# A change to a kernel

A Trainium2 kernel in raw Bass for eight cores. Each change is traced through the code before it is run; then its result is given, and at the end why.

## The inputs

From the reference program:

~~~python
D_MODEL = 1024
BATCH = 4
SEQ = 4096
DEPTH = 1
N_META = 16
CONV_WIDTH = D_MODEL
CONV_KERNEL = 31
POOL_WIDTH = D_MODEL
POOL_WINDOWS = (2, 4, 8, 16)
N_POOL_GROUPS = len(POOL_WINDOWS)
POOL_GROUP_DIM = POOL_WIDTH // N_POOL_GROUPS
N_BRANCHES = 2
D_FF = int(math.ceil(8 * D_MODEL / 3 / 256) * 256)
D_IN = 2 * CONV_WIDTH + POOL_WIDTH + N_BRANCHES * D_MODEL
RMS_EPS = 1e-6
LN_EPS = 1e-5
kernel_name = "hybrid_conv_pool_gated_encoder_block"
def setup_inputs(seed: int = 0) -> dict:
    key = jax.random.key(seed)
    ks = jax.random.split(key, 24)
    f32 = jnp.float32
    L, D = DEPTH, D_MODEL
    def nrm(k, shape, fan_in):
        return jax.random.normal(k, shape, f32) * (fan_in ** -0.5)
    def gain(k, shape):
        return 1.0 + 0.05 * jax.random.normal(k, shape, f32)
    return {
        "x": jax.random.normal(ks[0], (BATCH, SEQ, D), f32),
        "meta_tokens": jax.random.normal(ks[1], (N_META, D), f32),
        "g_mix": gain(ks[2], (L, D)),
        "w_in": nrm(ks[3], (L, D, D_IN), D),
        "b_gate": 0.02 * jax.random.normal(ks[4], (L, N_BRANCHES * D), f32),
        "w_dw": nrm(ks[5], (L, CONV_KERNEL, CONV_WIDTH), CONV_KERNEL),
        "b_dw": 0.02 * jax.random.normal(ks[6], (L, CONV_WIDTH), f32),
        "ln_g": gain(ks[7], (L, CONV_WIDTH)),
        "ln_b": 0.02 * jax.random.normal(ks[8], (L, CONV_WIDTH), f32),
        "w_conv_out": nrm(ks[9], (L, CONV_WIDTH, D), CONV_WIDTH),
        "w_pool": nrm(ks[10], (L, N_POOL_GROUPS, POOL_GROUP_DIM, POOL_GROUP_DIM), POOL_GROUP_DIM),
        "pool_scale": gain(ks[11], (L, POOL_WIDTH)),
        "w_pool_out": nrm(ks[12], (L, POOL_WIDTH, D), POOL_WIDTH),
        "w_o": nrm(ks[13], (L, D, D), D),
        "g_ffn": gain(ks[14], (L, D)),
        "w_ffn_gate": nrm(ks[15], (L, D, D_FF), D),
        "w_ffn_up": nrm(ks[16], (L, D, D_FF), D),
        "w_ffn_down": nrm(ks[17], (L, D_FF, D), D_FF),
        "g_final": gain(ks[18], (D,)),
    }
~~~

## The kernel

This version passes the check below. Parts that the changes do not touch are left out, as marked.

~~~python
import collections
import numpy as np
import concourse.bass as bass
import concourse.mybir as mybir
from concourse.bass_utils import run_bass_kernel_spmd
F32 = mybir.dt.float32
BF16 = mybir.dt.bfloat16
ALU = mybir.AluOpType
AF = mybir.ActivationFunctionType
D = 1024
KC = 8
SEQ = 4096
BATCH = 4
NMETA = 16
DFF = 2816
NFC = DFF // 128
NCORES = 8
TOK = 2048
TT = 512
NB = TOK // TT
# ... lines 21 to 23 left out
EXT = NPC * PW
# ... lines 25 to 31 left out
NSLOT = 9
NZT = 21
PIECES = ((0, 256), (256, 256), (512, 256), (768, 416), (1184, 448), (1632, 448))
NX = len(PIECES)
RW = TOK // 2 + 12
# ... lines 37 to 42 stand in the diff
PC_COLS = 96
START = """q00 q01 q03 q02 a00 a01 a02 a03 S0 q11 n00 q10 n01 a10 q12 q13 a11 a12 t00 a13 t02 S1 t01 q23 n10 t03
q21 q22 n11 t04 q20 t12 a21 a20 t15 t05 a22 a23 t10 S2 q33 q30 q31 t11 q32 n20 t13 n21 a30 t14 t16 t06 t21 t22 t23
# ... lines 46 to 52 left out
class Plan:
    def __init__(self):
        self.order = []
# ... lines 56 to 67 left out
    def put(self, *name):
        self.order.append(name)
    def pump(self, n):
        for _ in range(n):
# ... lines 72 to 91 left out
    def weight_names(self):
        w = self.weights
        w += [f"pool{c}" for c in range(KC)]
        for c in range(KC):
            w += [f"val{c}", f"gate{c}"]
        w += ["gA0", "gA1", "gB0", "wpl0", "wpl1", "wpl2", "wpl3", "po0", "po1", "gB1"]
        w += [f"po{n}" for n in range(2, KC - 1)]
        w += ["gA2", "co0", "gB2", "co1"]
# ... lines 100 to 107 stand in the diff
            if self.nld < len(self.weights):
                self.put("ld", self.nld)
                self.nld += 1
    def release(self, *names):
        for n in names:
            self.freed.append(n)
            self.load()
# ... lines 115 to 187 left out
        self.ztile("po7")
# ... lines 189 to 251 left out
    def gate(self, n, c, b):
        self.ztile((n, c, b))
        self.put(n, c, b)
# ... lines 255 to 264 left out
    def fold(self, g):
# ... lines 266 to 268 left out
        if g < 3:
            self.release(f"wpl{g}", f"po{2 * g}", f"po{2 * g + 1}")
        else:
            self.zfree.append((self.z["po7"], ("fold", 3, 1, 1)))
# ... lines 273 to 318 stand in the diff
        k = name[0]
        if k == "t":
            return [(name, [f"pool{name[2]}"])]
# ... lines 322 to 329 left out
            return [(name, [f"wpl{g}", f"po{2 * g}", f"po{2 * g + 1}"])]
        if k == "lnst":
            return [(("lm", name[1]), []), (("lq", name[1]), [])]
# ... lines 333 to 339 stand in the diff
    def count(self):
        self.nth = {}
        kinds = collections.Counter()
        self.tile, self.bank, self.before, self.final = {}, {}, {}, {}
        had = {}
        ring = 0
        for name in self.order:
            kinds[name[0]] += 1
            self.nth[name] = kinds[name[0]]
            for key, weights in self.tiles_of(name):
# ... lines 350 to 356 stand in the diff
                had[ring % 6] = key
                ring += 1
# ... lines 359 to 366 left out
class Queue:
    def __init__(self, engine):
        self.engine = engine
        self.passed = {}
    def wait_ge(self, sem, value):
        if value > self.passed.get(id(sem), 0):
            self.passed[id(sem)] = value
            self.engine.wait_ge(sem, value)
def build_nc():
    nc = bass.Bass("TRN2", target_bir_lowering=False)
    plan = Plan()
    nth, tile, z = plan.nth, plan.tile, plan.z
    def din(name, shape, dt=F32):
        return nc.dram_tensor(name, list(shape), dt, kind="ExternalInput")
# ... lines 381 to 387 left out
    w_fg = din("w_ffn_gate", [NFC, 128, 1024])
    w_fu = din("w_ffn_up", [NFC, 128, 1024])
# ... lines 390 to 394 left out
    out_d = nc.dram_tensor("out", [NB, 128, KC * TT], F32, kind="ExternalOutput")
# ... lines 396 to 398 left out
    top = nc.sbuf_top
    cur = [(nc.sbuf_base + 63) // 64 * 64]
    def at(name, shape, dt, off):
        t = nc.alloc_sbuf_tensor_at(name, list(shape), dt, offset=off)
        assert off + int(np.prod(shape[1:])) * mybir.dt.size(dt) <= top, (name, off, top)
        return t
# ... lines 405 to 411 left out
    pc = alloc("pc_s", [128, PC_COLS], F32)
    ones = alloc("ones_s", [128, 128], F32)
    invc = alloc("invc_s", [128, 32], F32)
# ... lines 415 to 418 left out
    oA = reserve(KC * EXT * 2)
    oB = reserve(KC * EXT * 4)
    oM = reserve(KC * TOK * 2)
    oW = reserve(16384)
    oS = reserve(NSLOT * 2048)
    oZ = reserve(NZT * 2048)
# ... lines 425 to 437 left out
    pmask = at("pmask_s", [128, 128], F32, oW + 8192)
# ... lines 439 to 447 left out
    aT = [at(f"aT{i}", [128, 2, HE], BF16, oZ + 24064 + i * EXT * 2) for i in range(2)]
    s12 = [at(f"s{i + 1}", [128, S_W], F32, oZ + 32384 + i * S_W * 4) for i in range(2)]
    zt = [at(f"zt{i}", [128, TT], F32, oZ + i * 2048) for i in range(NZT)]
    po7 = at("po7t", [128, 1024], BF16, oZ + z["po7"] * 2048)
# ... lines 452 to 472 stand in the diff
    d_rep = [sem(f"d_rep{i}") for i in range(6)]
    d_rg = [[sem(f"d_rg{h}_{c}") for c in range(KC)] for h in range(2)]
    d_xr = [sem(f"d_xr{b}") for b in range(NB)]
# ... lines 476 to 490 stand in the diff
    def par(ap):
        return ap.rearrange("p (e x) -> p e x", e=2)
    def alt(ap):
        return ap.rearrange("p (x e) -> p e x", e=2)
    def w(name, k):
        return (po7 if name == "po7" else slot[plan.slot[name]])[:, k * 128:(k + 1) * 128]
    def wps(g, km):
        return slot[plan.slot[f"wpl{g}"]][:, km * 512:km * 512 + 256]
    def bank(key):
        if key in (("lm", 0), ("lq", 0)):
            return ps[6 if key[0] == "lm" else 7]
        return ps[plan.bank[key]]
# ... lines 503 to 524 left out
    def far(h):
        return [g for g in range(NG) if (g % 3 if h else g % 2)]
# ... lines 527 to 534 stand in the diff
            return a_psb, nth[key]
        if k == "gt":
            return a_sg, nth[("vg",) + key[1:]]
# ... lines 538 to 547 left out
        if k == "fold":
            return (v_weff, (nth[key] + 1) // 2) if key[3] else (a_weff, (nth[key] + 1) // 2)
        if k == "lm":
            return a_ln, 4
        if k == "lq":
# ... lines 553 to 558 stand in the diff
            return v_f, nth[("gu",) + key[1:]]
        if k == "fd":
            return v_h2, nth[key]
# ... lines 562 to 579 left out
    def tensor(e):
        q = Queue(e)
        def empty(key):
            if plan.before[key] is not None:
                s, v = freed(plan.before[key])
                q.wait_ge(s, v)
        def loaded(name):
            if name == "po7":
                q.wait_ge(d_po7, 16)
            else:
                q.wait_ge(d_slot[plan.slot[name]], plan.loads[name])
# ... lines 591 to 599 left out
        for t in plan.order:
# ... lines 601 to 658 left out
            elif k == "lnst":
                h = t[1]
                tok = slice(h * TT, (h + 1) * TT)
# ... lines 662 to 667 left out
            elif k == "fold":
# ... lines 669 to 671 left out
                q.wait_ge(g_wps, 2 * (g + 1))
# ... lines 673 to 676 left out
            elif k == "wo":
# ... lines 678 to 680 left out
                def pair(i):
                    q.wait_ge(v_merge, 2 * nth["C", i, b])
                    return w(f"wo{c}", i), mrg[i][b]
                chain_of(bank(t)[:], pair)
            elif k == "rs":
# ... lines 686 to 708 stand in the diff
                n = t[1]
                m = FD_PARTS[n][2]
                if n < 4:
                    q.wait_ge(v_sumo, sumo(n, 7))
# ... lines 713 to 727 stand in the diff
        def act(out, in_, func, bias=None, scale=1.0):
            if bias is None:
                return e.activation(out=out, in_=in_, func=func, scale=scale)
            return e.activation(out=out, in_=in_, func=func, scale=scale, bias=bias)
        q.wait_ge(v_const, 3)
        act(warm[:], e_rms, AF.Ln, bias=e_rms)
        for t in plan.order:
            k = t[0]
            if k == "q":
                _, p, h = t
                if p > 0 or h < 2:
                    o, n = PIECES[p]
                    q.wait_ge(d_x[p], 16)
                    act(sqx[:, 2 * h:2 * h + 2, o:o + n], xb[p][:, 2 * h:2 * h + 2, :], AF.Square).then_inc(a_sqx, 1)
            elif k == "S":
                p = t[1]
                st = ps[6][:, 0:PIECES[p][1]]
# ... lines 745 to 761 left out
            elif k == "cv":
                _, g, h = t
                tok = slice(h * TT, (h + 1) * TT)
# ... lines 765 to 771 left out
            elif k in "AB":
# ... lines 773 to 777 left out
                col = c + (KC if k == "B" else 0)
# ... lines 779 to 782 left out
                    q.wait_ge(t_done, max(tile[t], tile["lq", 1]))
                    q.wait_ge(a_ln, 8)
                    act(weff[:, 2 * g + ki, 0:512], bank(t)[:], AF.Copy).then_inc(a_weff, 1)
            elif k == "lnst":
                h = t[1]
                tok = slice(h * TT, (h + 1) * TT)
                q.wait_ge(t_done, tile["lq", h])
                act(acc_q[:, tok], bank(("lm", h))[:], AF.Square).then_inc(a_ln, 1)
                act(zt[z["mean", h]][:], bank(("lm", h))[:], AF.Copy).then_inc(a_ln, 1)
            elif k == "lnr":
                h = t[1]
                tok = slice(h * TT, (h + 1) * TT)
# ... lines 795 to 798 left out
            elif k == "si":
                _, h, c = t
                q.wait_ge(v_ln, ln_at(h, 2 * c + 1))
                for g in (2 * c, 2 * c + 1):
                    act(actX[g][h], d_sb[g][:, h * TT:(h + 1) * TT], AF.Silu, bias=pc[:, PC_LNB + g:PC_LNB + g + 1],
                        scale=pc[:, PC_LNG + g:PC_LNG + g + 1]).then_inc(a_silu, 1)
            elif k == "wo":
                _, b, c = t
                q.wait_ge(v_h1, nth[t])
                if c == 0:
                    if b > 1:
                        q.wait_ge(t_done, tile["rs", b - 2])
                    out = ac1[b % 2]
                else:
                    if c > 3:
                        q.wait_ge(g_sumh, sumh(b, c - 3))
                    elif b > 0:
                        q.wait_ge(g_sumh, sumh(b - 1, {1: 7, 2: 5, 3: 6}[c]))
                    out = sq1[c % 3]
                act(out[:], h1b[b][:, c, :], AF.Square).then_inc(a_sqh, 1)
# ... lines 819 to 837 stand in the diff
                q.wait_ge(v_h2, nth[t])
# ... lines 839 to 851 stand in the diff
                m = FD_PARTS[n][2]
                q.wait_ge(t_done, tile[t])
                if n < 4:
                    if n > 0:
                        q.wait_ge(d_r[0], 16 * n)
                    act(rq[0][:, 0:m // 4], ps[6][:, 0:m // 4], AF.Ln, bias=e_rms).then_inc(a_rso, 1)
                    q.wait_ge(a_rso, 2 * n + 1)
# ... lines 859 to 868 stand in the diff
                    m = FD_PARTS[n][2]
                    q.wait_ge(d_r[1], 16 * (n + 1))
                    if n > 0:
                        q.wait_ge(v_out, KC * n)
                    act(ps[7][:, 0:m], rb[:, 0:m], AF.Copy).then_inc(a_take, 1)
    def vector(e):
        q = Queue(e)
        def tt(out, a, b, op):
            return e.tensor_tensor(out=out, in0=a, in1=b, op=op)
        def stt(out, a, s, b, op0, op1):
            return e.scalar_tensor_tensor(out=out, in0=a, scalar=s, in1=b, op0=op0, op1=op1)
        e.memset(ones[:], 1.0 / D).then_inc(v_const, 1)
        e.memset(eps[:, 0:1], RMS_EPS).then_inc(v_const, 1)
        e.memset(eps[:, 1:2], LN_EPS).then_inc(v_const, 1)
# ... lines 883 to 918 left out
        for t in plan.order:
# ... lines 920 to 974 left out
            elif k == "lnst":
                h = t[1]
                tok = slice(h * TT, (h + 1) * TT)
                q.wait_ge(t_done, tile["lq", h])
# ... lines 979 to 1003 left out
                    q.wait_ge(t_done, max(tile[t], tile["lq", 1]))
# ... lines 1005 to 1013 left out
            elif k == "C":
                _, c, b = t
                za, zb = zt[z["A", c, b]][:], zt[z["B", c, b]][:]
                q.wait_ge(t_done, tile[t])
                q.wait_ge(a_tanh, TANH["A", c, b])
                stt(za, za, 1.0, bank(t)[:], ALU.add, ALU.mult).then_inc(v_merge, 1)
                q.wait_ge(v_pool, nth["P", c, b])
                q.wait_ge(v_merge, 2 * nth[t] - 1)
                tt(mrg[c][b], za, zb, ALU.add).then_inc(v_merge, 1)
            elif k == "wo":
                _, b, c = t
                h = h1b[b][:, c, :]
                q.wait_ge(t_done, tile[t])
                q.wait_ge(d_xr[b], 16)
                stt(h, bank(t)[:], 0.5, h, ALU.mult, ALU.add).then_inc(v_h1, 1)
            elif k == "vn":
# ... lines 1030 to 1045 stand in the diff
                x = h2b[b % 3][:, c, o:o + m]
                q.wait_ge(t_done, tile[t])
# ... lines 1048 to 1062 stand in the diff
    def gpsimd(e):
        q = Queue(e)
        source = {}
        for c in range(KC):
            source |= {f"pool{c}": w_in.ap()[16 + c], f"val{c}": w_in.ap()[c], f"gate{c}": w_in.ap()[8 + c],
                       f"gA{c}": w_in.ap()[24 + c], f"gB{c}": w_in.ap()[32 + c], f"po{c}": w_po.ap()[c],
# ... lines 1069 to 1076 stand in the diff
                p = t[1]
                if p:
                    o, n = PIECES[p]
                    e.dma_start(out=xb[p][:].rearrange("p k t -> p (k t)"),
                                in_=xp_d.ap()[:, KC * o:KC * (o + n)]).then_inc(d_x[p], 16)
            elif k == "ld":
                name = plan.weights[t[1]]
                s = plan.slot[name]
                if t[1] >= NSLOT:
                    q.wait_ge(t_done, plan.final[plan.freed[t[1] - NSLOT]])
                    q.wait_ge(d_slot[s], plan.loads[name] - 16)
                e.dma_start(out=(slotf if name[:3] == "wpl" else slot)[s][:], in_=source[name]).then_inc(d_slot[s], 16)
# ... lines 1089 to 1111 left out
            elif k == "po7":
                q.wait_ge(v_acc, 30)
                e.dma_start(out=po7[:], in_=w_po.ap()[7]).then_inc(d_po7, 16)
            elif k == "sub":
                _, h, g = t
                d = d_sb[g][:, h * TT:(h + 1) * TT]
                q.wait_ge(a_ln, 2 * h + 2)
                e.tensor_tensor(out=d, in0=d, in1=zt[z["mean", h]][:], op=ALU.subtract).then_inc(g_sub, 1)
            elif k == "xr":
                b = t[1]
                if b == 0:
                    q.wait_ge(t_done, tile["P", 7, 3])
                    e.dma_start(out=h1b[0][:].rearrange("p k t -> p (k t)"), in_=xr_d.ap()[0]).then_inc(d_xr[0], 16)
            elif k == "wo":
                _, b, c = t
                if c > 0:
                    a = ac1[b % 2][:]
# ... lines 1129 to 1139 stand in the diff
        e.dma_start(out=xb[0][:].rearrange("p k t -> p (k t)"), in_=xp_d.ap()[:, 0:KC * PIECES[0][1]]).then_inc(d_x[0], 16)
        e.dma_start(out=pc[:], in_=pc_d.ap()).then_inc(d_pc, 16)
        e.dma_start(out=invc[:], in_=ic_d.ap()).then_inc(d_invc, 16)
        for t in plan.order:
            k = t[0]
            if k == "setup":
                q.wait_ge(v_u, KC * NX)
                e.dma_start(out=pmask[:], in_=pm_d.ap()).then_inc(d_pmask, 16)
            elif k == "im":
# ... lines 1149 to 1151 left out
                if c == 1:
                    q.wait_ge(v_win, max(windows(6), windows(7)))
# ... lines 1154 to 1165 left out
            elif k == "si":
                _, h, c = t
                q.wait_ge(a_silu, 2 * nth[t])
# ... lines 1169 to 1171 left out
            elif k == "xr":
                b = t[1]
                if b == 1:
                    q.wait_ge(d_slot[plan.slot["wo7"]], plan.loads["wo7"])
                if b:
                    q.wait_ge(t_done, tile["P", 7, 3])
                    if b == 2:
                        q.wait_ge(v_merge, 2 * nth["C", 7, 3])
                    e.dma_start(out=h1b[b][:].rearrange("p k t -> p (k t)"), in_=xr_d.ap()[b]).then_inc(d_xr[b], 16)
# ... lines 1181 to 1194 stand in the diff
                m = FD_PARTS[n][2]
                if n < 4:
                    q.wait_ge(a_rso, 2 * n + 2)
                    e.dma_start(out=r_d.ap()[n:n + 1, 0:m].rearrange("o (j m) -> (o j) m", j=4),
                                in_=rq[1][0::32, 0:m // 4]).then_inc(d_r[0], 16)
                    q.wait_ge(d_r[0], 16 * (n + 1))
                    if n > 0:
                        q.wait_ge(a_take, n)
                    e.dma_start(out=rb[:, 0:m], in_=bass.AP(r_d, n * TT, [[0, 128], [1, m]])).then_inc(d_r[1], 16)
            elif k == "on":
                n = t[1]
# ... lines 1206 to 1218 stand in the diff
        block.vector(vector)
        block.gpsimd(gpsimd)
        block.sync(sync)
# ... lines 1222 to 1225 left out
def _host_inputs(inputs):
# ... lines 1227 to 1233 left out
    pc = np.zeros((128, PC_COLS), f32)
    bg = arr("b_gate")
    for col, v in ((PC_BGA, bg[:D]), (PC_BGB, bg[D:]), (PC_PSC, arr("pool_scale")), (PC_GMIX, arr("g_mix")),
                   (PC_GFFN, arr("g_ffn")), (PC_GFIN, np.asarray(inputs["g_final"], f32))):
        pc[:, col:col + 8] = fm(v)
    for col, v in ((PC_BDW, arr("b_dw")), (PC_LNG, arr("ln_g")), (PC_LNB, arr("ln_b"))):
# ... lines 1240 to 1247 left out
    pmask = np.zeros((128, 128), f32)
# ... lines 1249 to 1265 left out
    for core in range(NCORES):
# ... lines 1267 to 1273 left out
        invc = np.zeros((128, 32), f32)
# ... lines 1275 to 1303 left out
    for core in range(NCORES):
# ... lines 1305 to 1307 left out
~~~

## The check

Each version is built for the chip and then run in the instruction-level simulator with its race detector on. The run must end, and the outputs must be finite and agree with the reference within bounds. A version can fail by a data race, a semaphore race, a deadlock, NaN or inf, wrong values, a read of memory that it has not written, or a refusal by the build. The simulator fills memory that was never written with NaN and refuses most reads of bytes that still belong to an earlier tile.

## Change 1, to the kernel above

~~~diff
--- before.py
+++ after.py
@@ -37,6 +37,12 @@
 RWP = 1040
 HALVES = ((0, 1024), (1024, 1024))
 S_W = 1040
+NJP = NFC // 2
+PRODUCTS = ("M3", "M2", "M1", "M6", "M5", "M4", "M7")
+PBANK = {"M3": 0, "M5": 0, "M2": 1, "M4": 1, "M1": 2, "M7": 2, "M6": 3}
+BLOCK = {0: (0, 1), 1: (1, 0), 2: (0, 0), 3: (1, 1)}
+ADDED = ("M5", "M4", "M7")
+SUMS = ("M2", "M1", "M6", "M5", "M7")
 FD_PARTS = ((0, 0, TT), (1, 0, TT), (2, 0, TT), (3, 0, 256), (3, 256, 256))
 (PC_BGA, PC_BGB, PC_PSC, PC_GMIX, PC_GFFN, PC_GFIN) = range(0, 48, 8)
 PC_BDW, PC_LNG, PC_LNB = 48, 64, 80
@@ -100,8 +106,6 @@
         for c in range(3, KC):
             w += [f"gA{c}", f"gB{c}", f"co{c - 1}"]
         w += ["co7"] + [f"wo{c}" for c in range(KC)]
-        for j in range(NFC):
-            w += [f"fg{j}", f"fu{j}"]
         self.nld = 0
     def load(self, n=1):
         for _ in range(n):
@@ -273,46 +277,82 @@
             self.release("wpl3", "po6")
         self.pump(2)
     def stage_ffn(self):
+        self.put("lg", 0)
         for b in range(NB):
             for c in range(KC):
                 self.put("wo", b, c)
-                if b == NB - 1:
-                    self.release(f"wo{c}")
-                if b > 1:
-                    self.put("vn", b - 2, c)
-                if c == KC - 1 and b > 0:
+                if b in (1, 2) and 0 < c < 6:
+                    self.put("sm", 0, "gu"[b - 1], SUMS[c - 1])
+                if b > 0 and c == 2:
                     self.put("rs", b - 1)
+                if b > 0 and c > 3:
+                    self.put("vn", b - 1, 2 * c - 8)
+                    self.put("vn", b - 1, 2 * c - 7)
+            if b == 1:
+                self.put("vs", 0, "M4")
+            if b == 2:
+                self.put("vs", 0, "M3")
+                self.put("vs", 0, "M1")
+        self.put("lg", 1)
+        for jp in range(NJP):
+            if jp + 2 < NJP:
+                self.put("lg", jp + 2)
+            if jp + 1 < NJP:
+                for kind in "gu":
+                    for m in SUMS:
+                        self.put("sm", jp + 1, kind, m)
+            if jp == NJP - 2:
+                self.put("wfd", 0)
+            if jp == 0:
+                self.put("gu", 0, 0)
+                self.put("rs", 3)
+                self.put("vs", 1, "M4")
+                for c in range(3):
+                    self.put("vn", 3, c)
+                self.put("gu", 0, 1)
+                for c in range(3, 7):
+                    self.put("vn", 3, c)
+                self.put("gu", 1, 0)
+                self.put("vn", 3, 7)
+                self.put("vs", 1, "M3")
+                self.put("vs", 1, "M1")
+                self.put("gu", 1, 1)
+                self.put("vs", 1, "M6")
+                self.put("vs", 1, "M7")
+                self.put("st", "g", 0, 1)
+                self.put("vs", 0, "M6")
+                self.put("vs", 0, "M7")
+                self.put("st", "u", 0, 1)
+                continue
+            for i in range(2):
+                self.put("st", "g", jp, i)
+                self.put("st", "u", jp, i)
+                if jp == NJP - 1 and i == 0:
+                    for c in range(1, 6):
+                        self.put("wfd", c)
+        self.put("h2", 0)
+        self.put("h2", 1)
+        self.put("wfd", 6)
+        self.put("wfd", 7)
         for c in range(KC):
-            self.put("vn", 2, c)
-        for j in range(2):
-            for b in range(2):
-                self.put("gu", j, b)
-        self.put("rs", 3)
-        for c in range(KC):
-            self.put("vn", 3, c)
-        self.put("gu", 0, 2)
-        self.put("gu", 1, 2)
-        self.put("gu", 0, 3)
-        self.release("fg0", "fu0")
-        self.put("gu", 1, 3)
-        self.release("fg1", "fu1")
-        for j in range(2, NFC):
-            for b in range(NB):
-                self.put("gu", j, b)
-            self.release(f"fg{j}", f"fu{j}")
-            if j < 2 + KC:
-                self.put("wfd", j - 2)
-        for b in range(3):
-            self.put("h2", b)
-        for n in range(len(FD_PARTS)):
+            self.put("fd", 0, c)
+            self.put("fd", 1, c)
+            if c == 4:
+                self.put("h2", 2)
+        for n in range(2, len(FD_PARTS)):
             for c in range(KC):
                 self.put("fd", n, c)
-                if c == 1 and n > 0:
+                if n == 2:
+                    if c in (1, 3):
+                        self.put("sp", c // 2)
+                    if c in (3, 5):
+                        self.put("on", c // 2 - 1)
+                    if c == 3:
+                        self.put("h2", 3)
+                elif c == 1:
                     self.put("sp", n - 1)
-                if c == (4 if n == 4 else 3) and n > 0:
+                elif c == n:
                     self.put("on", n - 1)
-                    if n == 1:
-                        self.put("h2", 3)
         self.put("sp", 4)
         self.put("on", 4)
     def tiles_of(self, name):
@@ -333,7 +373,9 @@
         if k == "wo":
             return [(name, [f"wo{name[2]}"])]
         if k == "gu":
-            return [(("fg",) + name[1:], [f"fg{name[1]}"]), (("fu",) + name[1:], [f"fu{name[1]}"])]
+            return [(("fg",) + name[1:], []), (("fu",) + name[1:], [])]
+        if k == "st":
+            return [(name + (m,), []) for m in PRODUCTS]
         if k in ("S", "cv", "P", "rs", "fd", "sp"):
             return [(name, [])]
         return []
@@ -350,7 +392,14 @@
                 self.tile[key] = len(self.tile) + 1
                 for w in weights:
                     self.final[w] = self.tile[key]
-                if key[0] in ("S", "rs", "sp") or key in (("lm", 0), ("lq", 0)):
+                if key[0] in ("S", "sp") or key in (("lm", 0), ("lq", 0)):
+                    continue
+                if key[0] in ("rs", "st"):
+                    b = 6 if key[0] == "rs" else 4 * (key[1] == "u") + PBANK[key[4]]
+                    self.bank[key] = b
+                    if key[-1] not in ("M5", "M4", "M7"):
+                        self.before[key] = had.get(b)
+                    had[b] = key
                     continue
                 self.bank[key] = ring % 6
                 self.before[key] = had.get(ring % 6)
@@ -452,21 +501,33 @@
     h1b = [at(f"h1b{i}", [128, KC, TT], F32, o) for i, o in enumerate((oM, oM + 16384, oZ + 16384, oW))]
     sq1 = [at(f"sq1_{i}", [128, TT], F32, oZ + i * 2048) for i in range(3)]
     ac1 = [at(f"ac1_{i}", [128, TT], F32, oZ + 6144 + i * 2048) for i in range(2)]
-    sgf = [at(f"sgf{i}", [128, TT], F32, oZ + 10240 + i * 2048) for i in range(3)]
-    vT = at("vT", [128, KC, TOK], BF16, oA)
-    foff = [oM + i * 4096 for i in range(8)] + [oW + i * 4096 for i in range(4)] + \
-           [oB + i * 4096 for i in range(10)]
+    rsd = at("rsd", [128, TT], F32, oZ + 14336)
+    voff = [{m: oA + 4096 * n for n, m in enumerate(("M2", "M7", "M6", "M5", "M1", "M3", "M4"))},
+            {"M2": oM, "M7": oM + 4096} | {m: oB + 8192 + 4096 * n for n, m in enumerate(("M6", "M5", "M1", "M3", "M4"))}]
+    vf = [{m: at(f"v{i}{m}", [128, 4, TT], BF16, o) for m, o in voff[i].items()} for i in range(2)]
+    vb = [[[vf[i]["M2"], vf[i]["M6"]], [vf[i]["M7"], vf[i]["M5"]]] for i in range(2)]
+    raw = [[at(f"fw{r}_{n}", [128, 1024], BF16, o) for n, o in enumerate(offs)] for r, offs in enumerate((
+        (oA + 28672, oA + 30720, oZ + 10240, oZ + 12288), [oS + 2048 * n for n in range(4)],
+        [oS + 2048 * n for n in range(4, 8)]))]
+    wsum = [{k: {m: at(f"ws{r}{k}{m}", [128, 512], BF16, o + 5120 * (k == "u") + 1024 * n) for n, m in enumerate(SUMS)}
+             for k in "gu"} for r, o in enumerate((oZ + 32768, oZ))]
+    sgf = [at(f"sgf{i}", [128, TT], F32, oM + 8192 + i * 2048) for i in range(4)]
+    c_m3, c_e, c_m1, c_12 = (at(n, [128, TT], F32, oM + 24576 + i * 2048) for i, n in enumerate(("c_m3", "c_e", "c_m1", "c_12")))
+    foff = [oM + 16384, oM + 20480, oB, oB + 4096] + [oB + 28672 + i * 4096 for i in range(9)] + \
+           [oZ + 16384 + i * 4096 for i in range(4)] + [oW + i * 4096 for i in range(4)] + [oA + 28672]
     fT = [at(f"fT{j}", [128, TOK], BF16, foff[j]) for j in range(NFC)]
     FDB = NFC * 128 * 2
-    fdoff = [oB + 40960 + i * FDB for i in range(4)] + [oZ + 16384 + i * FDB for i in range(4)]
-    rq = [at(f"rq{i}", [128, 128], F32, oZ + 38912 + i * 512) for i in range(2)]
-    rb = at("rb", [128, TT], F32, oZ + 38912 + 1024)
+    fdoff = [oS + 8192] + [oA + i * FDB for i in range(5)] + [oM + 24576, oZ + 32768]
     wfd = [at(f"wfd{c}", [128, NFC, 128], BF16, fdoff[c]) for c in range(KC)]
-    h2b = [at(f"h2b{i}", [128, KC, TT], F32, o) for i, o in enumerate((oA, oA + 16384, oS))]
+    rb = at("rb", [128, TT], F32, oZ + 32768 + FDB)
+    rq = [at(f"rq{i}", [128, 128], F32, oZ + 32768 + FDB + 2048 + i * 512) for i in range(2)]
+    sqo = [at(f"sqo{i}", [128, TT], F32, oS + i * 2048) for i in range(3)]
+    aco = [at(f"aco{i}", [128, TT], F32, oS + 8192 + FDB + i * 2048) for i in range(2)]
+    h2b = [at(f"h2b{i}", [128, KC, TT], F32, o) for i, o in enumerate((oM, oB + 8192, oZ))]
     ps = [nc.alloc_psum_tensor(f"ps{i}", [128, 512], F32) for i in range(8)]
     sem = nc.alloc_semaphore
     d_x = [sem(f"d_x{i}") for i in range(NX)]
-    d_pc, d_invc, d_pmask, d_po7, d_out = (sem(f"d_{n}") for n in ("pc", "invc", "pmask", "po7", "out"))
+    d_pc, d_invc, d_pmask, d_po7 = (sem(f"d_{n}") for n in ("pc", "invc", "pmask", "po7"))
     d_slot = [sem(f"d_slot{i}") for i in range(NSLOT)]
     d_cw = [sem(f"d_cw{i}") for i in range(4)]
     d_ad = [sem(f"d_ad{i}") for i in range(4)]
@@ -476,15 +537,17 @@
     d_h1 = [sem(f"d_h1{b}") for b in range(NB)]
     d_fd = [sem(f"d_fd{c}") for c in range(KC)]
     d_h2 = [sem(f"d_h2{i}") for i in range(3)]
+    d_fw = [[sem(f"d_fw{r}_{n}") for n in range(4)] for r in range(3)]
+    d_out = [sem(f"d_out{n}") for n in range(len(FD_PARTS))]
     d_r = [sem("d_rstore"), sem("d_rload")]
     t_done = sem("t_done")
-    a_sqx, a_rstd, a_psb, a_sg, a_conv, a_tanh, a_ln, a_silu, a_weff, a_sqh, a_rsh, a_gate, a_sqo, a_rso, a_take = (
+    a_sqx, a_rstd, a_psb, a_sg, a_conv, a_tanh, a_ln, a_silu, a_weff, a_sqh, a_rsh, a_gate, a_sqo, a_rso, a_take, a_copy = (
         sem(f"a_{n}") for n in ("sqx", "rstd", "psb", "sg", "conv", "tanh", "ln", "silu", "weff", "sqh", "rsh", "gate",
-                                "sqo", "rso", "take"))
-    v_const, v_sqx, v_u, v_hb, v_win, v_a, v_acc, v_ln, v_weff, v_pool, v_merge, v_h1, v_v, v_f, v_h2, v_sumo, v_out = (
+                                "sqo", "rso", "take", "copy"))
+    v_const, v_sqx, v_u, v_hb, v_win, v_a, v_acc, v_ln, v_weff, v_pool, v_merge, v_h1, v_v, v_f, v_h2, v_sumo, v_out, v_vs, v_st = (
         sem(f"v_{n}") for n in ("const", "sqx", "u", "hb", "win", "a", "acc", "ln", "weff", "pool", "merge", "h1", "v",
-                                "f", "h2", "sumo", "out"))
-    g_sub, g_wps, g_sumh = (sem(f"g_{n}") for n in ("sub", "wps", "sumh"))
+                                "f", "h2", "sumo", "out", "vs", "st"))
+    g_sub, g_wps, g_sumh, g_ws = (sem(f"g_{n}") for n in ("sub", "wps", "sumh", "ws"))
     e_rms, e_ln = eps[:, 0:1], eps[:, 1:2]
     def pcc(col, c):
         return pc[:, col + c:col + c + 1]
@@ -527,8 +590,20 @@
     LN_ALL = max(ln_at(1, g) for g in range(NG))
     def sumh(b, c):
         return 7 * b + c
+    SUMO = {}
+    for t in plan.order:
+        if t[0] == "fd":
+            SUMO[nth[t]] = SUMO.get(nth[t] - 1, 0) + (t[2] > 0 and t[1:] != (4, KC - 1))
     def sumo(n, c):
-        return 7 * n + c
+        return SUMO[nth["fd", n, c]]
+    GROUP = {}
+    for t in plan.order:
+        if t[0] == "st":
+            GROUP[t] = len([x for x in GROUP if x[1] == t[1]])
+    def gated(t, block):
+        return 4 + 4 * GROUP[t] + ((0, 1), (1, 1), (1, 0), (0, 0)).index(block) + 1
+    def product(t, block):
+        return 4 + 4 * GROUP[t] + ((1, 1), (0, 1), (1, 0), (0, 0)).index(block) + 1
     def freed(key):
         k = key[0]
         if k == "t":
@@ -553,6 +628,11 @@
             return v_ln, 2
         if k == "wo":
             return v_h1, nth[key]
+        if k == "rs":
+            return a_rsh, 2 * nth[key]
+        if k == "st":
+            block = BLOCK[PBANK[key[4]]]
+            return (a_gate, gated(key[:4], block)) if key[1] == "g" else (v_f, product(key[:4], block))
         if k == "fg":
             return a_gate, nth[("gu",) + key[1:]]
         if k == "fu":
@@ -686,23 +766,52 @@
                 n = t[1]
                 q.wait_ge(g_sumh, sumh(n, 7))
                 q.wait_ge(v_ln, LN_ALL)
-                q.wait_ge(a_rsh, max(2 * n - 1, 0))
+                q.wait_ge(a_rsh, 2 * n)
                 chain(ps[6][:], [(ones[:], ac1[n % 2][:])])
             elif k == "gu":
                 _, j, b = t
-                tok = slice(b * TT, (b + 1) * TT)
-                for key, name in ((("fg", j, b), f"fg{j}"), (("fu", j, b), f"fu{j}")):
-                    loaded(name)
+                for key, n in ((("fg", j, b), j), (("fu", j, b), 2 + j)):
+                    q.wait_ge(d_fw[0][n], 16)
                     empty(key)
                     def pair(i):
-                        q.wait_ge(v_v, KC * b + i + 1)
-                        return w(name, i), vT[:, i, tok]
+                        q.wait_ge(v_v, nth["vn", b, i])
+                        return raw[0][n][:, i * 128:(i + 1) * 128], vb[0][i // 4][b][:, i % 4, :]
                     chain_of(bank(key)[:], pair)
+            elif k == "st":
+                _, kind, jp, i = t
+                n = 2 * (kind == "u")
+                turn = 3 * (nth[t] - 1)
+                for m in PRODUCTS:
+                    if m in ("M3", "M4"):
+                        r = m == "M4"
+                        q.wait_ge(d_fw[jp % 3][n + r], 16 * (jp // 3 + 1))
+                        wt = raw[jp % 3][n + r][:, 512 * r:512 * r + 512]
+                    else:
+                        q.wait_ge(g_ws, nth["sm", jp, kind, m])
+                        wt = wsum[jp % 2][kind][m][:]
+                    if m in ("M2", "M5"):
+                        q.wait_ge(v_v, max(nth["vn", 2 * i + (m == "M5"), x] for x in range(KC)))
+                    else:
+                        q.wait_ge(v_vs, nth["vs", i, m])
+                    if m == "M5":
+                        q.wait_ge(a_copy, turn + 1)
+                    elif m == "M4":
+                        q.wait_ge(v_st, 5 * (nth[t] - 1) + 1)
+                    elif m == "M7":
+                        q.wait_ge(a_copy, turn + 2)
+                    else:
+                        empty(t + (m,))
+                    out = bank(t + (m,))[:]
+                    for x in range(4):
+                        mm = e.matmul(out, lhsT=wt[:, x * 128:(x + 1) * 128], rhs=vf[i][m][:, x, :],
+                                      start=x == 0 and m not in ADDED, stop=x == 3,
+                                      skip_group_check=m in ADDED)
+                    mm.then_inc(t_done, 1)
             elif k == "fd":
                 _, n, c = t
                 b, o, m = FD_PARTS[n]
                 q.wait_ge(d_fd[c], 16)
-                q.wait_ge(v_f, nth["gu", NFC - 1, b])
+                q.wait_ge(v_f, 4 * NFC)
                 empty(t)
                 chain(bank(t)[:, 0:m], [(wfd[c][:, j, :], fT[j][:, b * TT + o:b * TT + o + m]) for j in range(NFC)])
             elif k == "sp":
@@ -713,15 +822,15 @@
                     q.wait_ge(a_rso, max(2 * n - 1, 0))
                     for j in range(4):
                         i = e.matmul(ps[6][32 * j:32 * j + 32, 0:m // 4], lhsT=ones[:, 0:32],
-                                     rhs=ac1[n % 2][:, j * m // 4:(j + 1) * m // 4], start=True, stop=True,
+                                     rhs=aco[n % 2][:, j * m // 4:(j + 1) * m // 4], start=True, stop=True,
                                      tile_position=(0, 32 * j))
                     i.then_inc(t_done, 1)
                 else:
                     q.wait_ge(a_rso, 2 * n - 1)
                     q.wait_ge(v_sumo, sumo(n, 6))
-                    e.matmul(ps[6][:, 0:m], lhsT=ones[:], rhs=ac1[n % 2][:, 0:m], start=True, stop=False)
+                    e.matmul(ps[6][:, 0:m], lhsT=ones[:], rhs=aco[n % 2][:, 0:m], start=True, stop=False)
                     q.wait_ge(a_sqo, KC * len(FD_PARTS))
-                    e.matmul(ps[6][:, 0:m], lhsT=ones[:], rhs=sq1[(KC - 1) % 3][:, 0:m], start=False,
+                    e.matmul(ps[6][:, 0:m], lhsT=ones[:], rhs=sqo[(KC * len(FD_PARTS) - 1) % 3][:, 0:m], start=False,
                              stop=True).then_inc(t_done, 1)
     def scalar(e):
         q = Queue(e)
@@ -819,19 +928,38 @@
             elif k == "rs":
                 n = t[1]
                 q.wait_ge(t_done, tile[t])
-                q.wait_ge(g_sumh, sumh(min(n + 1, NB - 1), 6))
-                act(sq1[0][:], ps[6][:], AF.Ln, bias=e_rms).then_inc(a_rsh, 1)
+                act(ps[6][:], ps[6][:], AF.Ln, bias=e_rms).then_inc(a_rsh, 1)
                 q.wait_ge(a_rsh, 2 * n + 1)
                 if n > 0:
-                    q.wait_ge(v_v, KC * n)
-                act(ps[7][:], sq1[0][:], AF.Exp, scale=-0.5).then_inc(a_rsh, 1)
+                    q.wait_ge(v_v, nth["vn", n - 1, KC - 1])
+                act(rsd[:], ps[6][:], AF.Exp, scale=-0.5).then_inc(a_rsh, 1)
             elif k == "gu":
                 _, j, b = t
                 key = ("fg", j, b)
                 q.wait_ge(t_done, tile[key])
-                if nth[t] > 3:
-                    q.wait_ge(v_f, nth[t] - 3)
-                act(sgf[(nth[t] - 1) % 3][:], bank(key)[:], AF.Silu).then_inc(a_gate, 1)
+                q.wait_ge(d_h1[0], 16)
+                act(sgf[nth[t] - 1][:], bank(key)[:], AF.Silu).then_inc(a_gate, 1)
+            elif k == "st":
+                n = nth[t] - 1
+                base = 4 * (t[1] == "u")
+                q.wait_ge(d_h1[1], 16)
+                q.wait_ge(t_done, tile[t + ("M3",)])
+                q.wait_ge(v_st, 5 * n)
+                act(c_m3[:], ps[base][:], AF.Copy).then_inc(a_copy, 1)
+                q.wait_ge(v_st, 5 * n + 2)
+                act(c_m1[:], ps[base + 2][:], AF.Copy).then_inc(a_copy, 1)
+                q.wait_ge(t_done, tile[t + ("M5",)])
+                act(c_12[:], ps[base][:], AF.Copy).then_inc(a_copy, 1)
+                if t[1] == "g":
+                    for block, b in (((0, 1), 0), ((1, 1), 3), ((1, 0), 1), ((0, 0), 2)):
+                        if b == 3:
+                            q.wait_ge(v_st, 5 * n + 3)
+                        elif b == 1:
+                            q.wait_ge(v_st, 5 * n + 4)
+                        elif b == 2:
+                            q.wait_ge(v_st, 5 * n + 5)
+                        q.wait_ge(v_f, product(t, block) - 4)
+                        act(sgf[b][:], ps[b][:], AF.Silu).then_inc(a_gate, 1)
             elif k == "fd":
                 _, n, c = t
                 b, o, m = FD_PARTS[n]
@@ -839,13 +967,11 @@
                 if c == 0:
                     if n > 1:
                         q.wait_ge(t_done, tile["sp", n - 2])
-                    out = ac1[n % 2]
+                    out = aco[n % 2]
                 else:
-                    if c > 3:
-                        q.wait_ge(v_sumo, sumo(n, c - 3))
-                    elif n > 0:
-                        q.wait_ge(v_sumo, sumo(n - 1, {1: 7, 2: 5, 3: 6}[c]))
-                    out = sq1[c % 3]
+                    if nth[t] > 3:
+                        q.wait_ge(v_sumo, SUMO[nth[t] - 3])
+                    out = sqo[(nth[t] - 1) % 3]
                 act(out[:, 0:m], h2b[b % 3][:, c, o:o + m], AF.Square).then_inc(a_sqo, 1)
             elif k == "sp":
                 n = t[1]
@@ -859,10 +985,10 @@
                     act(rq[1][:, 0:m // 4], rq[0][:, 0:m // 4], AF.Exp, scale=-0.5).then_inc(a_rso, 1)
                 else:
                     q.wait_ge(v_sumo, sumo(n, 6))
-                    act(sq1[0][:, 0:m], ps[6][:, 0:m], AF.Ln, bias=e_rms).then_inc(a_rso, 1)
+                    act(sqo[1][:, 0:m], ps[6][:, 0:m], AF.Ln, bias=e_rms).then_inc(a_rso, 1)
                     q.wait_ge(a_rso, 2 * n + 1)
                     q.wait_ge(v_out, KC * n)
-                    act(ps[7][:, 0:m], sq1[0][:, 0:m], AF.Exp, scale=-0.5).then_inc(a_take, 1)
+                    act(ps[7][:, 0:m], sqo[1][:, 0:m], AF.Exp, scale=-0.5).then_inc(a_take, 1)
             elif k == "on":
                 n = t[1]
                 if n < 4:
@@ -1030,16 +1156,70 @@
                 _, b, c = t
                 q.wait_ge(a_rsh, 2 * (b + 1))
                 q.wait_ge(v_h1, nth["wo", b, c])
-                stt(vT[:, c, b * TT:(b + 1) * TT], h1b[b][:, c, :], pcc(PC_GFFN, c), ps[7][:], ALU.mult,
+                if b == 2:
+                    q.wait_ge(d_h1[0], 16)
+                elif b == 3:
+                    q.wait_ge(t_done, tile["wo", 3, KC - 1])
+                stt(vb[b // 2][c // 4][b % 2][:, c % 4, :], h1b[b][:, c, :], pcc(PC_GFFN, c), rsd[:], ALU.mult,
                     ALU.mult).then_inc(v_v, 1)
+            elif k == "vs":
+                _, i, m = t
+                (b11, b12), (b21, b22) = vb[i]
+                a, b, op = {"M1": (b11, b22, ALU.add), "M3": (b12, b22, ALU.subtract), "M4": (b21, b11, ALU.subtract),
+                            "M6": (b12, b11, ALU.add), "M7": (b21, b22, ALU.add)}[m]
+                q.wait_ge(v_v, nth["vn", 2 * i + (m != "M4"), KC - 1])
+                if m in ("M6", "M7"):
+                    q.wait_ge(v_vs, nth["vs", i, "M3" if m == "M6" else "M4"])
+                    if i == 0:
+                        q.wait_ge(t_done, tile["fu", 1, 1])
+                elif i == 1:
+                    q.wait_ge(t_done, tile["wo", 3, KC - 1])
+                tt(vf[i][m][:], a[:], b[:], op).then_inc(v_vs, 1)
             elif k == "gu":
                 _, j, b = t
                 key = ("fu", j, b)
                 q.wait_ge(t_done, tile[key])
                 q.wait_ge(a_gate, nth[t])
-                if j < 12:
-                    q.wait_ge(d_h1[(0, 1, 3)[j // 4]], 16)
-                tt(fT[j][:, b * TT:(b + 1) * TT], bank(key)[:], sgf[(nth[t] - 1) % 3][:], ALU.mult).then_inc(v_f, 1)
+                q.wait_ge(d_h1[1], 16)
+                tt(fT[j][:, b * TT:(b + 1) * TT], bank(key)[:], sgf[nth[t] - 1][:], ALU.mult).then_inc(v_f, 1)
+            elif k == "st":
+                _, kind, jp, i = t
+                n = 5 * (nth[t] - 1)
+                base = 4 * (kind == "u")
+                p12, p21, p11, p22 = (ps[base + x][:] for x in range(4))
+                def gate(bk, row, col):
+                    j = 2 * jp + row
+                    o = (2 * i + col) * TT
+                    g = ("st", "g", jp, i)
+                    q.wait_ge(a_gate, gated(g, (row, col)))
+                    if 13 <= j < NFC - 1:
+                        q.wait_ge(d_h1[2 if j < 17 else 3], 16)
+                    tt(fT[j][:, o:o + TT], ps[4 + bk][:], sgf[bk][:], ALU.mult).then_inc(v_f, 1)
+                q.wait_ge(a_copy, 3 * (nth[t] - 1) + 1)
+                q.wait_ge(t_done, tile[t + ("M2",)])
+                tt(c_e[:], c_m3[:], p21, ALU.subtract).then_inc(v_st, 1)
+                q.wait_ge(t_done, tile[t + ("M1",)])
+                q.wait_ge(v_st, n + 1)
+                tt(p11, p11, c_e[:], ALU.add).then_inc(v_st, 1)
+                q.wait_ge(a_copy, 3 * (nth[t] - 1) + 2)
+                q.wait_ge(t_done, tile[t + ("M6",)])
+                tt(p22, p22, c_m1[:], ALU.add).then_inc(v_st, 1)
+                if kind == "u":
+                    q.wait_ge(v_st, n + 3)
+                    gate(3, 1, 1)
+                    q.wait_ge(a_copy, 3 * (nth[t] - 1) + 3)
+                    gate(0, 0, 1)
+                q.wait_ge(a_copy, 3 * (nth[t] - 1) + 3)
+                q.wait_ge(t_done, tile[t + ("M4",)])
+                tt(c_m3[:], p21, c_12[:], ALU.subtract).then_inc(v_st, 1)
+                if kind == "u":
+                    gate(1, 1, 0)
+                q.wait_ge(t_done, tile[t + ("M7",)])
+                q.wait_ge(v_st, n + 4)
+                tt(p11, p11, c_m3[:], ALU.add).then_inc(v_st, 1)
+                if kind == "u":
+                    q.wait_ge(v_st, n + 5)
+                    gate(2, 0, 0)
             elif k == "fd":
                 _, n, c = t
                 b, o, m = FD_PARTS[n]
@@ -1048,15 +1228,16 @@
                 q.wait_ge(d_h2[b % 3], 16 * (b // 3 + 1))
                 tt(x, bank(t)[:, 0:m], x, ALU.add).then_inc(v_h2, 1)
                 if c > 0 and (n, c) != (4, KC - 1):
-                    a = ac1[n % 2][:, 0:m]
+                    a = aco[n % 2][:, 0:m]
                     q.wait_ge(a_sqo, nth[t])
-                    q.wait_ge(v_sumo, sumo(n, c - 1))
-                    tt(a, a, sq1[c % 3][:, 0:m], ALU.add).then_inc(v_sumo, 1)
+                    if c > 1:
+                        q.wait_ge(v_sumo, sumo(n, c - 1))
+                    tt(a, a, sqo[(nth[t] - 1) % 3][:, 0:m], ALU.add).then_inc(v_sumo, 1)
             elif k == "on":
                 n = t[1]
                 b, o, m = FD_PARTS[n]
                 q.wait_ge(a_take, n + 1)
-                q.wait_ge(v_h2, KC * (n + 1))
+                q.wait_ge(v_h2, nth["fd", n, KC - 1])
                 for c in range(KC):
                     x = h2b[b % 3][:, c, o:o + m]
                     stt(x, x, pcc(PC_GFIN, c), ps[7][:, 0:m], ALU.mult, ALU.mult).then_inc(v_out, 1)
@@ -1069,8 +1250,6 @@
                        f"co{c}": w_co.ap()[c], f"wo{c}": w_o.ap()[c]}
         for g in range(4):
             source[f"wpl{g}"] = w_pl.ap()[g]
-        for j in range(NFC):
-            source |= {f"fg{j}": w_fg.ap()[j], f"fu{j}": w_fu.ap()[j]}
         for t in plan.order:
             k = t[0]
             if k == "x":
@@ -1129,11 +1308,42 @@
                     q.wait_ge(a_sqh, nth[t])
                     q.wait_ge(g_sumh, sumh(b, c - 1))
                     e.tensor_tensor(out=a, in0=a, in1=sq1[c % 3][:], op=ALU.add).then_inc(g_sumh, 1)
+            elif k == "lg":
+                jp = t[1]
+                if jp == 0:
+                    q.wait_ge(t_done, tile["B", 7, 3])
+                    q.wait_ge(v_merge, 2 * nth["C", 7, 3])
+                elif jp < 3:
+                    q.wait_ge(t_done, tile["wo", 3, KC - 1])
+                else:
+                    q.wait_ge(t_done, tile["st", "u", jp - 3, 1, "M7"])
+                for n in range(4):
+                    q.wait_ge(d_fw[jp % 3][n], 16 * (jp // 3))
+                    e.dma_start(out=raw[jp % 3][n][:], in_=(w_fu if n > 1 else w_fg).ap()[2 * jp + n % 2]).then_inc(
+                        d_fw[jp % 3][n], 16)
+            elif k == "sm":
+                _, jp, kind, m = t
+                n = 2 * (kind == "u")
+                top, low = raw[jp % 3][n], raw[jp % 3][n + 1]
+                a11, a12, a21, a22 = top[:, 0:512], top[:, 512:1024], low[:, 0:512], low[:, 512:1024]
+                a, b, op = {"M2": (a21, a22, ALU.add), "M1": (a11, a22, ALU.add), "M6": (a21, a11, ALU.subtract),
+                            "M5": (a11, a12, ALU.add), "M7": (a12, a22, ALU.subtract)}[m]
+                q.wait_ge(d_fw[jp % 3][n], 16 * (jp // 3 + 1))
+                q.wait_ge(d_fw[jp % 3][n + 1], 16 * (jp // 3 + 1))
+                if jp == 1:
+                    q.wait_ge(a_rsh, 2 * NB)
+                elif jp > 1:
+                    q.wait_ge(t_done, tile["st", kind, jp - 2, 1, "M7"])
+                e.tensor_tensor(out=wsum[jp % 2][kind][m][:], in0=a, in1=b, op=op).then_inc(g_ws, 1)
             elif k == "wfd":
                 c = t[1]
-                q.wait_ge(t_done, tile["wo", NB - 1, KC - 1])
-                if c > 3:
-                    q.wait_ge(d_h1[2], 16)
+                if c == 0:
+                    q.wait_ge(t_done, tile["st", "u", NJP - 3, 1, "M7"])
+                elif c < 6:
+                    q.wait_ge(t_done, tile["st", "u", NJP - 1, 0, "M7"])
+                else:
+                    q.wait_ge(t_done, tile["st", "u", NJP - 1, 1, "M7"])
+                    q.wait_ge(v_f, 4 * NFC)
                 e.dma_start(out=wfd[c][:].rearrange("p j m -> p (j m)"), in_=w_fd.ap()[c]).then_inc(d_fd[c], 16)
     def sync(e):
         q = Queue(e)
@@ -1181,14 +1391,15 @@
             elif k == "vn":
                 _, b, c = t
                 if c == KC - 1:
-                    q.wait_ge(v_v, KC * (b + 1))
+                    q.wait_ge(v_v, nth[t])
                     e.dma_start(out=h1_d.ap()[b], in_=h1b[b][:].rearrange("p k t -> p (k t)")).then_inc(d_h1[b], 16)
             elif k == "h2":
                 b = t[1]
                 q.wait_ge(d_h1[b], 16)
-                q.wait_ge(t_done, tile["fu", NFC - 1, 3])
+                q.wait_ge(t_done, tile["st", "u", NJP - 1, 1, "M7"])
+                q.wait_ge(v_f, 4 * NFC)
                 if b == 3:
-                    q.wait_ge(d_out, 16)
+                    q.wait_ge(d_out[0], 16)
                 e.dma_start(out=h2b[b % 3][:].rearrange("p k t -> p (k t)"), in_=h1_d.ap()[b]).then_inc(d_h2[b % 3], 16)
             elif k == "sp":
                 n = t[1]
@@ -1206,13 +1417,14 @@
                 b, o, m = FD_PARTS[n]
                 if m == TT:
                     q.wait_ge(v_out, KC * (n + 1))
-                    e.dma_start(out=out_d.ap()[b], in_=h2b[b % 3][:].rearrange("p k t -> p (k t)")).then_inc(d_out, 16)
+                    e.dma_start(out=out_d.ap()[b], in_=h2b[b % 3][:].rearrange("p k t -> p (k t)")).then_inc(d_out[n], 16)
                 else:
                     for c in range(0, KC, 2):
                         q.wait_ge(v_out, KC * n + c + 2)
                         e.dma_start(out=out_d.ap()[b].rearrange("p (k t) -> p k t", k=KC)[:, c:c + 2, o:o + m],
-                                    in_=h2b[b % 3][:, c:c + 2, o:o + m]).then_inc(d_out, 16)
-        q.wait_ge(d_out, 16 * (3 + 2 * 4))
+                                    in_=h2b[b % 3][:, c:c + 2, o:o + m]).then_inc(d_out[n], 16)
+        for n, (b, o, m) in enumerate(FD_PARTS):
+            q.wait_ge(d_out[n], 16 if m == TT else 64)
     with nc.Block() as block:
         block.tensor(tensor)
         block.scalar(scalar)
~~~

### Trace

1. Hunks in order.
- Constants: seven Strassen products, their PSUM banks (`PBANK`) and output blocks.
- Weight list: `fg`/`fu` slot loads removed; `stage_ffn` reordered, with new kinds `lg`, `sm`, `vs`, `st`.
- `tiles_of`/`count`: `gu` without slots, `st` with seven tiles, fixed banks (g: 0-3, u: 4-7), `rs` recorded on bank 6.
- SBUF map: `rsd`, `vf`, `raw`, `wsum`, `sgf`, `c_*`, `fT`, `wfd`, `rb`, `rq`, `sqo`, `aco`, `h2b`.
- Semaphores `d_fw`, `d_out[n]`, `a_copy`, `v_vs`, `v_st`, `g_ws`; helpers `SUMO`, `gated`, `product`; then each engine's branches.

2. Algebra. `top`/`low` are rows 2jp and 2jp+1; columns 0:512 are contraction chunks 0-3. `vb` stores b11 in M2's buffer, b12 in M6's, b21 in M7's, b22 in M5's. M3 uses `raw[..][n][:, 0:512]`=a11, M4 uses `raw[..][n+1][:, 512:1024]`=a22. Bank 0 = M3+M5 = C12. Bank 1 = M2+M4 = C21. `c_e`=M3-M2, bank 2 becomes M1+M3-M2, copied to `c_m1`; bank 3 = M6+that = C22. M7 adds on bank 2, then `c_m3`=M2+M4-M3-M5 is added, giving M1+M7+M4-M5 = C11. All four blocks are right.

3. Does M7 really add onto data that VectorE wrote? M1's x==0 matmul has `start`, so the bits of bank 2 are set. The Trainium skill states for PSUM that VectorE writes neither set nor clear those bits, so M7 with start=False accumulates. M5 and M4 follow M3 and M2 the same way.

4. PSUM order inside a group. M5 waits `a_copy` turn+1 (M3 copied), M4 waits `v_st` +1 (M2 read), M7 waits `a_copy` turn+2 (bank 2 copied after `v_st` 5n+2). Silu of bank 0 follows the scalar queue's wait on M5; bank 3 waits 5n+3, bank 1 5n+4, bank 2 5n+5. The u gates wait `v_st` n+3, `a_copy` 3, `t_done` M4, `v_st` n+5. No two engines meet in a bank. Each vector instruction has at most one PSUM input.

5. Group entry. M3, M2, M1, M6 call `empty`; `had` holds the last key of each bank, and `freed` maps it to `gated` or `product`. The scalar order (0,1),(1,1),(1,0),(0,0) equals `gated`; vector's (1,1),(0,1),(1,0),(0,0) equals `product`. Bank 6 first follows `("rs",3)`, freed at `a_rsh` 8. Bank 7 has no recorded predecessor; its old readers belong to layer norm, and PE has already passed `v_ln` LN_ALL in `rs`.

6. Does `sgf[3]` get overwritten early in group 0? Scalar waits `product`-4 = 1 there, while `gu`(1,1) read it at `v_f` 4. It also waits `v_st` 3, from vector instructions queued after that `gu`. The page calls VectorE strict FIFO, so those later completions come after the read. Direct counts protect the later groups: block (1,1) of group 1 waits exactly 5. This holds, though it is less direct than the others.

7. In-place `vs`. M6 overwrites b12 after `v_vs` of M3; M7 overwrites b21 after M4. For i=0 both wait `tile["fu",1,1]`, the last raw reader. `vs`(0,M4) needs only block 0 and waits `vn`(0,7). `vs` for i=1 waits `wo`(3,7) before writing oB.

8. V buffers. `vn` b=2 writes oM..+8192, over `h1b[0]`, after `d_h1[0]`. b=3 writes oB+8192..16384 after `wo`(3,7). b=0,1 write oA, after the PE has reached `rs`. `rsd` is rewritten only after `v_v` of the previous block's last `vn`.

9. Weights ring. `lg` 0 waits B(7,3) and C(7,3). `lg` 1 and 2 wait `wo`(3,7), freeing the slots. `lg` 3 waits `st u 0 1 M7`, which follows `gu`, the g group and all sums of jp 0 through `g_ws`. Last: `lg` 10 into raw[1] waits jp 7. `wsum[1]` covers `sq1`/`ac1` (oZ..10240) and waits `a_rsh` 8, after rs 3 read `ac1[1]`. jp>1 waits the group two pairs earlier. On gpsimd, `lg` jp+2 and `sm` jp+1 both wait on jp-1 products whose sums are already queued earlier: no cycle.

10. Gate destinations. `sgf` lies in `h1b[0]` (`d_h1[0]`), `c_*` and fT 0-1 in `h1b[1]` (`d_h1[1]`), fT 13-16 in `h1b[2]`, 17-20 in `h1b[3]`: the printed waits match. fT 4-12 end at oB+65536. fT[21] covers raw[0][0:2], last used at jp 9, and is written in jp 10. The values of `NPC` and `PW`, from which EXT is formed, are left out, so oB's end is not added up.

11. `v_f` total: 4 from `gu`, plus 21 u groups of 4 = 88 = 4*NFC. The `fd`, `h2` and `wfd` 6, 7 waits use it. `wfd` 0 at oS+8192 overlays raw[2], last used at jp 8, its wait. `wfd` 1-5 end at oA+28160, over vf[0], after `st u 10 0 M7`. `wfd` 6 overlays `c_*`; 7 overlays wsum[0]; `rq` ends at oZ+41472 within 43008.

12. Output part. `SUMO` accumulates in plan order, so interleaved fd 0/1 count properly. sqo index nth-1 mod 3 waits `SUMO[nth-3]`; sp 4 reads sqo[39%3=0], and Ln writes sqo[1], whose reader is before sumo(4,6). Can scalar fd(2,0), waiting sp 0, block sp 0? PE reaches sp 0 after fd(2,1), needing only vector counts from fd 0 and 1; vector fd(2,0) needs no scalar result before fd(2,1), which follows fd(0,7). It closes. Sync runs sp 0, sp 1, on 0; sp 1 waits `a_take` 1, and scalar's on 0 needs only the sp 0 load. `h2` 3 follows on 0 and waits `d_out[0]`.

13. Removed waits: `rs` no longer writes `sq1`, so its `g_sumh` wait goes with it. With `fg`/`fu` gone, nine initial slots cover the eight remaining `wo` loads, so none is stranded.

14. Weighing. No certain fault appears. The riskiest accesses are `sgf[3]` in group 0, closed by `q.wait_ge(v_st, 5 * n + 3)` plus vector order, and the accumulation over vector data in bank 2, closed by `a_copy` turn+2. Bf16 sums add some rounding, and unseen lines remain. The forecast is a pass.

Verdict before the run: it passes the check (chance of passing: 77 in 100).

### Result

The version passed the check. It also gave the right result on a Trainium2 chip.

## Why change 1 passed

A near version failed with a data race:

~~~text
PsumBankConflict: PSUM bank conflict (core 0): Activation READ(ps1) and the earlier DVE READ(ps1) both use PSUM bank 1, partitions 0-31, and nothing orders them: the earlier instruction is DVE instruction #446 and engine Activation is only synchronized with DVE instructions through #445.
Prior Instruction I-8591 : DVE TensorTensor out=[dt.float32@c_m3_213_set:[[512, 128], [1, 512]]] in=[dt.float32@ps1_set:[[512, 128], [1, 512]], dt.float32@c_12_216_set:[[512, 128], [1, 512]]] op=AluOpType.subtract  update:S[v_st]++1
[cut]
~~~

From that version to this one:

~~~diff
--- before.py
+++ after.py
@@ -956,5 +956,5 @@
                             q.wait_ge(v_st, 5 * n + 3)
                         elif b == 1:
-                            q.wait_ge(t_done, tile[t + ("M4",)])
+                            q.wait_ge(v_st, 5 * n + 4)
                         elif b == 2:
                             q.wait_ge(v_st, 5 * n + 5)
@@ -1208,5 +1208,5 @@
                     q.wait_ge(v_st, n + 3)
                     gate(3, 1, 1)
-                    q.wait_ge(t_done, tile[t + ("M5",)])
+                    q.wait_ge(a_copy, 3 * (nth[t] - 1) + 3)
                     gate(0, 0, 1)
                 q.wait_ge(a_copy, 3 * (nth[t] - 1) + 3)
~~~

The place most likely to break is PSUM bank 1 of a gate group, which two engines read. VectorE forms `tt(c_m3[:], p21, c_12[:], ALU.subtract)` from it, then ScalarE applies `act(sgf[b][:], ps[b][:], AF.Silu)` to it. In the near version the branch for bank 1 waited for `tile[t + ("M4",)]` in place of a count of the subtract. That orders the Silu behind TensorE, but the VectorE subtract waits on the same M4, so nothing kept the two reads apart. The message names this pair: the DVE instruction I-8591 reads `ps1` and writes `c_m3`, and ScalarE was synchronized only through #445. That fits the earlier wait on `v_st` 5n + 3, likely met by the `p22` add. This version waits `q.wait_ge(v_st, 5 * n + 4)`, the subtract's own increment.

The second hunk closes the mirror case in an up group. ScalarE copies bank 4 to `c_12`, and `gate(0, 0, 1)` reads the same bank. M5's completion puts both after TensorE but does not order them against each other; `q.wait_ge(a_copy, 3 * (nth[t] - 1) + 3)` puts the gate after the copy. The message shown does not name that pair, so that this hunk was needed too is inferred from the code.

The deciding rule comes from the Trainium skill on PSUM, and the message agrees: two engines must not use one bank and quadrant together, read against read included. The near version on a chip: not run.

The trace in hindsight. The forecast was right. Step 4 decided it: "bank 1 5n+4" and "`a_copy` 3" are the two waits that the near version lacked at those points (it had the `a_copy` wait only after `gate(0, 0, 1)`). Step 14 left this read-against-read pair out when it picked the riskiest accesses, naming `sgf[3]` and bank 2 instead. Recounted and right: 88 for `v_f`, 5 for group 1, 28160, 41472 and 43008. Step 13's initial loads, step 10's end of oB and step 5's earlier readers of bank 7 rest partly on left-out lines; the pass shows no fault there on this run. It also settles the bf16 rounding that step 14 left open, for these inputs.

To carry over. When a change lets ScalarE and VectorE both use a matmul result, check for each PSUM bank that the later one waits on the other's increment, not only on the matmul's, even if both only read.
